# A change to a kernel

A Trainium2 kernel in raw Bass. Each change is traced through the code before it is run; then its result is given, and at the end why.

## The inputs

From the reference program:

~~~python
D_MODEL = 1024
BATCH = 1
SEQ = 512
DEPTH = 2
GRID_W = 64
CTX_LEN = 256
EPS = 1e-6
POOL_WINDOWS = (2, 4, 8, 16)
POOL_GROUPS = len(POOL_WINDOWS)
POOL_GROUP_DIM = D_MODEL // 8
POOL_WIDTH = POOL_GROUPS * POOL_GROUP_DIM
SGU_HEADS = 4
SGU_HEAD_DIM = D_MODEL // 8
SGU_WIDTH = SGU_HEADS * SGU_HEAD_DIM
CHUNK = 128
AB_IN = 2 * POOL_WIDTH + 3 * SGU_WIDTH
AB_MIX = POOL_WIDTH + SGU_WIDTH
FNET_HEADS = 4
FNET_HEAD_DIM = D_MODEL // 8
FNET_WIDTH = FNET_HEADS * FNET_HEAD_DIM
MLA_HEADS = 8
QK_NOPE = 64
QK_ROPE = 32
V_DIM = 64
Q_LORA = D_MODEL // 4
KV_LORA = D_MODEL // 8
MLA_WIDTH = MLA_HEADS * V_DIM
CD_IN = 2 * FNET_WIDTH + Q_LORA + KV_LORA + QK_ROPE + MLA_WIDTH
CD_MIX = FNET_WIDTH + MLA_WIDTH
ROPE_AXIS = QK_ROPE // 2
ROPE_BASE = 10000.0
Q_BLOCK = 128
ALPHA = (2 * DEPTH) ** 0.25
BETA = (8 * DEPTH) ** -0.25
N_EVEN = (DEPTH + 1) // 2
N_ODD = DEPTH // 2
DEPTH_2 = 1
MEM_LEN = 256
NEG_INF = -1e30
CONV_WIDTH = 512
CONV_KERNEL = 31
NSA_HEADS = 8
def setup_inputs(seed=0):
    out = dict(first_inputs(seed))
    for name, value in second_inputs(seed + 1).items():
        if name != "x":
            out[name + "_2"] = value
    return out
def setup_inputs(seed=0):
    import zlib
    import numpy as np
    out = dict(_drawn_inputs(seed))
    spreads = {}
    factors = {'ctx': 8.0,
     'c_ctx': 8.0,
     'ab_b_mod': 8.0,
     'ab_pool_scale': 8.0,
     'ab_sgu_b': 8.0,
     'ab_ln_b': 5.016,
     'cd_b_mod': 8.0,
     'cd_q_norm': 8.0,
     'cd_kv_norm': 8.0,
     'cd_w_q_up': 8.0,
     'cd_w_kv_up': 4.739,
     'cd_ln_b': 4.885,
     'mix_norm_g_2': 6.101,
     'conv_dw_b_2': 3.562,
     'conv_ln_g_2': 6.211,
     'conv_ln_b_2': 7.481,
     'cmp_pos_2': 8.0,
     'cmp_b1_2': 8.0,
     'cmp_b2_2': 8.0,
     'mem_q_norm_g_2': 8.0,
     'mem_kv_norm_g_2': 8.0,
     'peer_norm_g_2': 8.0,
     'peer_w_q_2': 4.14,
     'peer_sub_keys_2': 4.157,
     'peer_u_2': 4.603,
     'peer_v_2': 4.144,
     'final_norm_g_2': 2.823}
    for name, (base, spread) in spreads.items():
        noise = np.random.default_rng([zlib.crc32(name.encode()), seed]).standard_normal(out[name].shape)
        drawn = base * np.exp(spread * noise) if base else spread * noise
        out[name] = __import__('jax').numpy.asarray(drawn.astype(out[name].dtype))
    for name, factor in factors.items():
        out[name] = (out[name] * factor).astype(out[name].dtype)
    return out
~~~

## The kernel

This version passes the check below. Parts that the changes do not touch are left out, as marked.

~~~python
import numpy as np
import concourse.bass as bass
from concourse import mybir
from contextlib import ExitStack
D, L, LC, P = 1024, 512, 256, 128
T = L + LC
KC = D // P
EPS = 1e-6
ALPHA = 4 ** 0.25
NEG = -1e30
SEGS = [(0, L), (L, LC)]
POOL_WINDOWS = (2, 4, 8, 16)
HEADS, QK, DV = 8, 96, 64
N_CMP = 31
TAPS = 31
# ... lines 16 to 33 left out
VEC_SIZES = [("cond", 16), ("ab_b_mod", 24), ("cd_b_mod", 24), ("pool_scale", 4), ("ab_ln_g", 8), ("ab_ln_b", 8),
             ("cd_ln_g", 8), ("cd_ln_b", 8), ("q_norm", 2), ("kv_norm", 1), ("mix_g", 8), ("memq_g", 8),
             ("memkv_g", 8), ("peer_g", 8), ("conv_w", 4 * TAPS), ("conv_b", 4), ("conv_ln_g", 4), ("conv_ln_b", 4),
             ("cmp_b1", 2), ("cmp_b2", 1), ("inv_freq", 1), ("cmp_valid", 1), ("iota16", 16)]
N_VEC = sum(n for _, n in VEC_SIZES)
# ... lines 39 to 80 left out
def build(nc, a, out):
# ... lines 82 to 88 left out
    with ctx:
        def sem(name):
            return ctx.enter_context(nc.semaphore(name))
        KB = 256
        arena = ctx.enter_context(nc.sbuf_tensor("arena", [P, 195 * KB + 64], fp32))
        vec = ctx.enter_context(nc.sbuf_tensor("vec", [P, N_VEC], fp32))
# ... lines 95 to 98 left out
        extra = ctx.enter_context(nc.sbuf_tensor("extra", [P, 512], fp32))
# ... lines 100 to 112 left out
        vcol, at = {}, 0
        for name, n in VEC_SIZES:
            vcol[name] = at
            at += n
        def vc(name, i=0, n=1):
            return vec[:, vcol[name] + i:vcol[name] + i + n]
# ... lines 119 to 174 left out
        KS = area(120, L)
        KW = area(122, L)
        VSW = area(124, 4, 256)
        CMPW1 = area(128, 2, 16, P)
        UC = area(144, 4, L + TAPS - 1)
        CA = area(153, 4, L)
        CACC = area(161, 4, L)
# ... lines 182 to 225 left out
        PQW = area(128, 4, KC, P)
        SUBK = area(152, 16, P)
        PQ = area(168, 4, HL)
        S4 = area(172, 4, 256)
        SQB = area(32, 4, HL)
        SUMA = area(168, HL)
        SUMB = area(36, HL)
        VARB = area(37, HL)
        TMPB = area(38, HL)
        RSB = area(39, HL)
        DOTS = area(192, N_ROWS)
        GATES = NEWTON[:, 0:N_ROWS].rearrange("p (n k) -> p n k", k=16)
        IDX = NEWTON[:, N_ROWS:2 * N_ROWS].bitcast(i32).rearrange("p (n k) -> p n k", k=16)
        ROW = [area(kb, 2 * D) for kb in ROW_KB]
        FING = HNT[1]
        JUNK = HNT[0]
        LAST_G = HNT[2]
        W2 = area(88, 2, P)
        W2R = area(89, 2, P)
        CAND = area(90, 16, 16)
        CANDR = area(91, 256)
        EQ = area(92, 16, 16)
        DIAG = [area(93 + i / 2, P) for i in range(4)]
        mod_ab = sm(48).rearrange("p (c s) -> p c s", s=2)
        mod_cd = sm(48).rearrange("p (c s) -> p c s", s=2)
        cond = extra[:, 0:8 * 32].rearrange("p (k s) -> p k s", s=32)
        PART = extra[:, 0:512]
        sel = sm(2)
        FOLD = sm(P)
        stats = sm(24 * 6).rearrange("p (n s) -> p n s", s=6)
        mv = sm(48).rearrange("p (n s) -> p n s", s=2)
        sgu_rstd = sm(24)
        sgu_var = sm(24)
        sgu_tmp = sm(24)
        mx = sm(8)
        nmx = sm(8)
        rsum = sm(8)
        rinv = sm(8)
        gates_tok = sm(96).rearrange("p (t n) -> p t n", n=24)
        cmp_bias = sm(2)
        spare_col = sm(1)
        cmx = sm(8)
        csum = sm(8)
        tval = sm(32)
        tidx = sm(32).bitcast(u32)
        tidf = sm(32)
        best = sm(16)
        nbest = sm(1)
        pos = sm(16).bitcast(u32)
        pa = sm(16).bitcast(u32)
        pb = sm(16).bitcast(u32)
        paf = sm(16)
        pbf = sm(16)
        exf = sm(32)
        gexp = sm(16)
        gsum = sm(1)
        fold_g = sm(16).rearrange("p (k s) -> p k s", s=2)
        fold_b = sm(16).rearrange("p (k s) -> p k s", s=2)
        alpha_g = sm(8)
        alpha_b = sm(8)
        fsq = sm(4)
        frt = sm(4)
        ftmp = sm(4)
        eps_col = sm(1)
        last_sq = sm(2)
        last_var = sm(1)
        last_rstd = sm(1)
        bank_full = [sem(f"bank_full{b}") for b in range(8)]
        bank_free = [sem(f"bank_free{b}") for b in range(8)]
        w_full = [sem(f"w_full{s}") for s in range(RING + 2)]
        names = """w_used small_loaded inputs_loaded const_ready fold_ready dve_step cond_ready mod_ab_ready mod_cd_ready
# ... lines 297 to 303 stand in the diff
        S = {n: sem(n) for n in names}
        row_full = [sem(f"row_full{i}") for i in range(len(ROW_KB))]
        def bank(j, n=512, lo=0, p0=0, p1=P):
            return psum[p0:p1, j[0] * 512 + lo:j[0] * 512 + lo + n]
        def claim(pe, j):
            if j[1] > 1:
                pe.wait_ge(bank_free[j[0]], j[1] - 1)
        def done(ins, j):
            ins.then_inc(bank_full[j[0]], 1)
        def full(eng, j):
            eng.wait_ge(bank_full[j[0]], j[1])
        def freed(ins, j):
            ins.then_inc(bank_free[j[0]], 1)
        def read_out(eng, jobs):
            last = {}
            for b, n in jobs:
                last[b] = max(n, last.get(b, 0))
            for b, n in last.items():
                eng.wait_ge(bank_free[b], n)
        J = Jobs()
        j_mod_ab_rows = J.turn(4)
        j_mod_ab = J.turn(1)
        j_ab_tok = J.turn(12)
        j_ab_feat = J.turn(24)
        j_pool = J.turn(8)
        j_gate_rows = J.turn(2)
        j_poolw = J.turn(8)
        j_mod_cd_rows = J.turn(1)
        j_gate = J.turn(1)
        j_sgu = J.turn(8)
        j_mod_cd_rows += J.turn(3)
        mean_ab = J.turn(2)
        means = [j[0] for j in mean_ab]
        j_ab_out = J.turn(16, means)
        j_mod_cd_rows += J.turn(2, means)
        j_cd_lo = J.turn(1, means)
        j_part_ab = J.turn(1, means)
        j_cd_hi = J.turn(1, means)
        j_ln_ab = [mean_ab, J.turn(1, means)]
        j_part_ab += J.turn(1, means)
        j_ln_ab[1] += J.turn(1, means)
        j_cq = J.turn(2)
        j_ckv = J.turn(2)
        j_kr = J.turn(2)
        j_fin = J.turn(4)
        j_part_mem = J.turn(1)
        j_fg = J.turn(4)
        j_rms_mem = J.turn(1)
        j_dg = J.turn(4)
        j_lora = J.turn(3)
        j_dft1 = J.turn(8)
        j_dft2 = J.turn(4)
        j_fnet = J.turn(4)
        j_krr = J.turn(1)
        j_qup, j_qrr = J.turn(1), []
        for h in range(1, 8):
            j_qup += J.turn(1)
            j_qrr += J.turn(1)
        j_qrr += J.turn(1)
        j_kup = J.turn(8)
        j_vup = J.turn(6)
        N1 = 32
        j_s1 = [None] * N1
        j_pt1 = [None] * N1
        j_o1 = [None] * 4
        for i in range(N1):
            j_s1[i] = J.take(2 * (i % 2))
            j_pt1[i] = J.take(4)
            if i % 8 == 0:
                j_o1[i // 8] = J.take(6 + (i // 8) % 2)
        J.align()
# ... lines 375 to 453 left out
        def _(sp):
            sp.dma_start(vec[:, :], a["vec"]).then_inc(S["small_loaded"], 16)
# ... lines 456 to 486 left out
        def _(pe):
# ... lines 488 to 493 left out
            def feat(j, w, src, lo, n, m=P, ready=None):
                claim(pe, j)
                kc = KC
                for k in range(kc):
                    if ready is not None:
                        pe.wait_ge(S["h_ready"], ready + k + 1)
                    ins = mm(bank(j, n, p1=m), w[:, k, 0:m], src[:, k, lo:lo + n], start=(k == 0), stop=(k == kc - 1))
# ... lines 501 to 518 left out
            def release_block(job):
                pe.wait_ge(bank_full[job[0]], job[1])
                pe.sem_inc(S["w_used"], 1)
            def chunk_sum(job, src, n, count):
                claim(pe, job)
                pe.wait_ge(S["chunks_summed"], count)
                done(mm(bank(job, n), ones[:, :], src, start=True, stop=True), job)
            def output(name, jobs, src, segs):
                for c in range(8):
                    if c % 4 == 0:
                        w = weights(name, c // 4)
                    for s, (lo, n) in enumerate(segs):
                        feat(jobs[len(segs) * c + s], w[:, c % 4, :, :], src, lo, n)
                    if c % 4 == 3:
                        release_block(jobs[len(segs) * c + len(segs) - 1])
            def norm_sum(job, src, lo, n, kc, ready, r0):
                claim(pe, job)
                for k in range(kc):
                    pe.wait_ge(ready, r0 + k + 1)
                    ins = mm(bank(job, n), ones[:, :], src[:, k, lo:lo + n], start=(k == 0), stop=(k == kc - 1))
                done(ins, job)
            def norm_parts(job, src, lo, n, kc, ready, r0):
                claim(pe, job)
                for k in range(kc):
                    pe.wait_ge(ready, r0 + k + 1)
                    q = k % 4
                    ins = mm(bank(job, n, 0, 32 * q, 32 * q + 32), ones[:, 0:32], src[:, k, lo:lo + n],
                             start=(k < 4), stop=(k >= kc - 4))
                done(ins, job)
            def norm_total(job, part, n):
                read_out(pe, [part])
                claim(pe, job)
                done(mm(bank(job, n), FOLD[:, :], PART[:, 0:n], start=True, stop=True), job)
# ... lines 552 to 577 left out
            for g in range(4):
                for s, (tiles, first) in enumerate(((4, 0), (2, 4))):
                    j = j_pool[2 * g + s]
                    claim(pe, j)
                    for t in range(tiles):
                        src = [q for q in (t - 1, t, t + 1) if 0 <= q < tiles]
                        for q in src:
                            m = 3 if q == t - 1 else 4 if q == t + 1 else (0 if t == 0 else 2 if t == tiles - 1 else 1)
                            ins = mm(bank(j, P, t * P), A_tok[:, first + q, g * P:(g + 1) * P], POOLM[:, g, m, :],
                                     start=(q == src[0]), stop=(q == src[-1]))
# ... lines 588 to 713 left out
            def values1(i):
# ... lines 715 to 726 left out
                if qt == 3:
                    done(ins, jo)
                    pe.wait_ge(bank_full[jo[0]], jo[1])
                    pe.sem_inc(S["pt_used"], 1)
# ... lines 731 to 779 left out
            for t in range(4):
                if t == 2:
# ... lines 782 to 785 left out
                    for c, src in enumerate((KS, KW)):
                        claim(pe, j_kr2[c])
                        done(mm(bank(j_kr2[c]), RMAT[:, :], src[:, :], start=True, stop=True), j_kr2[c])
# ... lines 789 to 794 left out
            for kv in range(2):
                j = j_hid[kv]
                claim(pe, j)
                for lp in range(16):
                    src = KC2[:, kv, :, 2 * lp:2 * lp + 16 * (N_CMP - 1) + 1:16]
                    ins = mm(bank(j, 2 * N_CMP), CMPW1[:, kv, lp, :], src, start=(lp == 0), stop=(lp == 15))
# ... lines 801 to 814 left out
            def cmp_scores(jj, g):
# ... lines 816 to 818 left out
                else:
                    pe.wait_ge(S["cmp_first"], jj + 1)
# ... lines 821 to 824 left out
                if g == 0:
                    ins.then_inc(S["cmp_first"], 1)
                else:
                    done(ins, j)
            def cmp_transpose(jj):
                j = j_cpt[jj]
                claim(pe, j)
                pe.wait_ge(S["cmp_ready"], jj + 1)
# ... lines 833 to 837 left out
            def cmp_values(jj):
# ... lines 839 to 845 left out
                ins.then_inc(S["cmp_pt_used"], 1)
            def scores2(p):
                for i in (2 * p, 2 * p + 1):
                    claim(pe, j_s2[i])
                for i in (2 * p, 2 * p + 1):
# ... lines 851 to 853 left out
                    src = KW if br else KS
                    q = QR[r:r + 64, jj, qt * P:(qt + 1) * P]
                    done(mm(bank(j_s2[i], n), q, src[r:r + 64, 0:n], start=True, stop=True), j_s2[i])
# ... lines 857 to 864 left out
            def values2(p):
# ... lines 866 to 875 left out
                if last:
                    done(ins, jo)
                    pe.wait_ge(bank_full[jo[0]], jo[1])
                    pe.sem_inc(S["pt_used"], 1)
# ... lines 880 to 904 left out
            for p in range(32):
# ... lines 906 to 923 left out
                if p == 17:
                    norm_sum(j_ln_cv[0][0], CACC, 0, L, 4, S["conv_y"], 0)
# ... lines 926 to 930 left out
            pe.wait_ge(S["mix_conv"], 4)
# ... lines 932 to 995 left out
            def mem_o_step(s, first, last):
                for n in range(first, last):
                    c, k = divmod(n, KC)
# ... lines 999 to 1005 left out
                    if k == KC - 1:
                        done(ins, j)
                        if s == 1 and c % 4 == 3:
                            pe.wait_ge(bank_full[j[0]], j[1])
                            pe.sem_inc(S["mem_o_used"], 1)
# ... lines 1011 to 1013 left out
            def token_major(job, src, m0, t):
                claim(pe, job)
                for m in range(4):
                    ins = nc.tensor.transpose(bank(job, P, m * P), src[:, m0 + m, t * P:(t + 1) * P], ident[:, :])
                done(ins, job)
            def query_steps(hp, first, last):
# ... lines 1020 to 1022 left out
                for n in range(first, last):
                    p, k = divmod(n, KC)
# ... lines 1025 to 1029 left out
                if last == 2 * KC:
                    done(ins, j)
                    if hp % 2 == 1:
                        pe.wait_ge(bank_full[j[0]], j[1])
                        pe.sem_inc(S["pq_used"], 1)
            def key_scores(hp):
# ... lines 1036 to 1038 left out
                for m in range(4):
                    t, p = divmod(m, 2)
# ... lines 1041 to 1043 left out
            def weighted_rows(b):
                for i in BATCHES[b]:
                    n, e = divmod(i, 16)
# ... lines 1047 to 1059 left out
                    if last:
                        pe.wait_ge(bank_full[j_y[t][1][0]], j_y[t][1][1])
                        pe.sem_inc(S["row_used"], 1)
                    else:
                        ins.then_inc(S["row_used"], 1)
            def second_half(b):
# ... lines 1066 to 1077 left out
                if e + 5 <= b < e + 9:
                    t, q = divmod(b - e - 5, 2)
                    token_major(j_tx[1][b - e - 5], XB, 4 * q, t)
                if 92 <= b < 96:
                    t, q = divmod(b - 92, 2)
# ... lines 1083 to 1128 left out
        def _(act):
# ... lines 1130 to 1137 left out
            def part_out(job, n):
                copy_out(job, PART[:, 0:n], n)
            act.wait_ge(S["small_loaded"], 48)
            act.wait_ge(S["const_ready"], 1)
            fn(cond[:, :, 0:2], vc("cond", 0, 16).rearrange("p (k s) -> p k s", s=2), ACT.Silu).then_inc(S["cond_ready"], 1)
# ... lines 1143 to 1168 left out
            def squares(dst, src, lo, n, kc, ready=None, r0=0):
                for k in range(kc):
                    if ready is not None:
                        act.wait_ge(ready, r0 + k + 1)
                    fn(dst[:, k, lo:lo + n], src[:, k, lo:lo + n], ACT.Square).then_inc(S["squared"], 1)
# ... lines 1174 to 1217 left out
            for n in range(8):
                t, hp = divmod(n, 2)
# ... lines 1220 to 1257 left out
            for k in range(KC):
                act.wait_ge(S["scaled"], 16 + k + 1)
                fn(SQ[:, k, 0:L], X[:, k, 0:L], ACT.Square, bias=vc("cd_ln_b", k), scale=vc("cd_ln_g", k))\
# ... lines 1261 to 1287 left out
            act.wait_ge(S["conv_pad"], 1)
            full(act, j_kct[0])
            freed(fn(KCT[:, 0:N_CMP], bank(j_kct[0], N_CMP), ACT.Identity, bias=vc("cmp_b2")), j_kct[0])
            copy_out(j_vct[0], VCT[0:N_CMP, 0:64], 64, p1=N_CMP, free=False)
            copy_out(j_vct[0], VCT[64:64 + N_CMP, 64:P], 64, p0=64, p1=64 + N_CMP, lo=64)
            def cmp_exp(jj):
                act.wait_ge(S["cmp_shifted"], jj + 1)
                fn(PC[:, :, 0:N_CMP], PC[:, :, 0:N_CMP], ACT.Exp, scale=0.125).then_inc(S["cmp_exp"], 1)
            def cmp_pt(jj):
                if jj:
                    act.wait_ge(S["cmp_pt_used"], jj)
# ... lines 1299 to 1314 left out
            cmp_exp(0)
            for p in range(32):
# ... lines 1317 to 1323 left out
                if p % 8 == 3 and p < 24:
                    cmp_exp(p // 8 + 1)
# ... lines 1326 to 1329 left out
                if p == 18:
                    squares(SQ2, CACC, 0, L, 4, S["centered"], 24)
# ... lines 1332 to 1335 left out
                if p == 25:
                    for c in range(4):
                        act.wait_ge(S["scaled"], 24 + c + 1)
                        fn(CACC[:, c, :], CACC[:, c, :], ACT.Silu, bias=vc("conv_ln_b", c), scale=vc("conv_ln_g", c))\
                            .then_inc(S["mix_conv"], 1)
# ... lines 1341 to 1402 left out
            def diagonals(b):
                act.wait_ge(S["wgt_ready"], b + 1)
                for i in BATCHES[b]:
                    if i >= 4:
                        act.wait_ge(S["row_used"], i - 3)
                    n, e = divmod(i, 16)
# ... lines 1409 to 1416 left out
            def second_half(b):
# ... lines 1418 to 1434 left out
                if e + 8 <= b < e + 12:
                    t, q = divmod(b - e - 8, 2)
                    copy_out(j_tx[1][b - e - 8], HTT[2 + t][:, 512 * q:512 * q + 512])
                if 94 <= b < 98:
                    t, q = divmod(b - 94, 2)
# ... lines 1440 to 1493 left out
        def _(dve):
# ... lines 1495 to 1511 left out
            def modulation_sums(job, bias, dst, first, n):
                full(dve, job)
                ins = v.tensor_tensor(dst[:, first:first + n, :], bank(job, 2 * n).rearrange("p (c s) -> p c s", s=2),
                                      vc(bias, first, n).rearrange("p (c o) -> p c o", o=1).to_broadcast([P, n, 2]), ALU.add)
# ... lines 1516 to 1552 left out
            for i in range(8):
                g, s = divmod(i, 2)
# ... lines 1555 to 1559 left out
            for i in range(8):
                g, s = divmod(i, 2)
# ... lines 1562 to 1564 left out
                freed(v.scalar_tensor_tensor(out=GA[:, g, lo:lo + n], in0=bank(j, n), scalar=vc("pool_scale", g),
                                             in1=GA[:, g, lo:lo + n], op0=ALU.mult, op1=ALU.mult), j)
            modulation_sums(j_gate[0], "ab_b_mod", mod_ab, 16, 8)
            def gate_bias(i):
                h, s = divmod(i, 2)
# ... lines 1570 to 1573 left out
            for i in range(8):
                h, s = divmod(i, 2)
# ... lines 1576 to 1584 left out
            def add_chunk(dst, src, first):
                if summed[0]:
                    dve.wait_ge(S["chunks_summed"], summed[0])
                if first:
                    ins = v.tensor_copy(dst, src)
                else:
                    ins = v.tensor_tensor(dst, dst, src, ALU.add)
# ... lines 1592 to 1629 left out
            def rms_apply(rs, gain, src, dst, n, kc=KC):
                for k in range(kc):
                    v.scalar_tensor_tensor(out=dst[:, k, 0:n], in0=src[:, k, 0:n], scalar=vc(gain, k), in1=rs,
# ... lines 1633 to 1640 left out
            def per_chunk(name):
                return vc(name, 0, KC).rearrange("p (k o) -> p k o", o=1).to_broadcast([P, KC, 2])
# ... lines 1643 to 1645 left out
            v.tensor_scalar(alpha_g[:, :], vc("ab_ln_g", 0, KC), ALPHA, None, ALU.mult)
            link(v.tensor_scalar(alpha_b[:, :], vc("ab_ln_b", 0, KC), ALPHA, None, ALU.mult))
            dve.sem_inc(S["mod_cd_ready"], 1)
# ... lines 1649 to 1659 left out
            for k in range(KC):
                v.scalar_tensor_tensor(out=MEMT[:, k, :], in0=MEMT[:, k, :], scalar=vc("memkv_g", k), in1=RSM[:, :],
# ... lines 1662 to 1665 left out
            for c in range(2):
                v.scalar_tensor_tensor(out=CQ[:, c, :], in0=CQ[:, c, :], scalar=vc("q_norm", c), in1=RSQ[:, :],
                                       op0=ALU.mult, op1=ALU.mult).then_inc(S["lora_ready"], 1)
            for lo, n in SEGS:
                v.scalar_tensor_tensor(out=CKV[:, lo:lo + n], in0=CKV[:, lo:lo + n], scalar=vc("kv_norm"),
# ... lines 1671 to 1690 left out
                read_out(dve, [j])
            def row_max(i, j, n, scale):
                c = i % 8
                full(dve, j)
                link(v.reduce_max(mx[:, c:c + 1], bank(j, n), axis=AX))
                v.tensor_scalar(nmx[:, c:c + 1], mx[:, c:c + 1], -scale, None, ALU.mult).then_inc(S["p_max"], 1)
            def normalise(i, j, buf, gate=None):
                c = i % 8
                if j is not None:
                    read_out(dve, [j])
                link(v.reciprocal(rinv[:, c:c + 1], rsum[:, c:c + 1]))
                if gate is None:
                    v.tensor_scalar(buf, buf, rinv[:, c:c + 1], None, ALU.mult).then_inc(S["p_ready"], 1)
                else:
                    v.tensor_scalar(buf, buf, rinv[:, c:c + 1], gate, ALU.mult, ALU.mult).then_inc(S["p_ready"], 1)
            row_max(0, j_s1[0], T, QK ** -0.5)
            row_max(1, j_s1[1], T, QK ** -0.5)
            for i in range(N1):
                normalise(i, j_s1[i], PB[:, i % 2, :])
                if i + 2 < N1:
                    row_max(i + 2, j_s1[i + 2], T, QK ** -0.5)
                if i % 8 == 3 and i > 3:
                    j = j_o1[i // 8 - 1]
                    full(dve, j)
                    freed(v.tensor_tensor(DG[:, i // 8 - 1, :], bank(j), DG[:, i // 8 - 1, :], ALU.mult), j)
            j = j_o1[3]
            full(dve, j)
            freed(v.tensor_tensor(DG[:, 3, :], bank(j), DG[:, 3, :], ALU.mult), j)
            MAGIC = 1.5 * 2.0 ** 23
            TWO_PI = 2 * np.pi
            c1 = 6.28125
            c2 = float(np.float32(TWO_PI - c1))
            c3 = float(np.float32(TWO_PI - c1 - c2))
            PI = float(np.nextafter(np.float32(np.pi), np.float32(0)))
            dve.wait_ge(S["pos_loaded"], 16)
            link(v.tensor_copy(ANG[:, :], POSI[:, :]))
            link(v.tensor_scalar(ANG[:, :], ANG[:, :], vc("inv_freq"), None, ALU.mult))
            link(v.tensor_scalar(ANK[:, :], ANG[:, :], 1.0 / TWO_PI, MAGIC, ALU.mult, ALU.add))
            link(v.tensor_scalar(ANK[:, :], ANK[:, :], MAGIC, None, ALU.subtract))
            for c in (c1, c2, c3):
                link(v.scalar_tensor_tensor(out=ANG[:, :], in0=ANK[:, :], scalar=-c, in1=ANG[:, :], op0=ALU.mult, op1=ALU.add))
            v.tensor_scalar(ANG[:, :], ANG[:, :], PI, -PI, ALU.min, ALU.max).then_inc(S["angles"], 1)
            dve.wait_ge(S["angles"], 1)
            link(v.tensor_scalar(ANK[:, :], ANG[:, :], np.pi / 2, None, ALU.is_gt))
            link(v.scalar_tensor_tensor(out=ANK[:, :], in0=ANK[:, :], scalar=-TWO_PI, in1=ANG[:, :], op0=ALU.mult, op1=ALU.add))
            link(v.tensor_scalar(ANK[:, :], ANK[:, :], np.pi / 2, None, ALU.add))
            v.tensor_scalar(ANK[:, :], ANK[:, :], PI, -PI, ALU.min, ALU.max).then_inc(S["angles"], 1)
            dve.wait_ge(S["residual"], KC)
            for c in range(8):
                j = j_cd_out[c]
                full(dve, j)
                freed(v.scalar_tensor_tensor(out=X[:, c, 0:L], in0=bank(j), scalar=mod_cd[:, 16 + c, 0:1],
                                             in1=X[:, c, 0:L], op0=ALU.mult, op1=ALU.add), j)
                read_out(dve, [j])
                add_chunk(SUM2[:, :], X[:, c, 0:L], c == 0)
            read_out(dve, j_cd_out)
            center(j_ln_cd[0][0], X, 0, L, KC, D)
            invert(j_ln_cd[1][0], RS2[:, :], D)
            scale(RS2[:, :], X, 0, L, KC)
            for k in range(KC):
                dve.wait_ge(S["squared"], 24 + k + 1)
                v.tensor_scalar(X[:, k, 0:L], X[:, k, 0:L], vc("cd_ln_g", k), vc("cd_ln_b", k), ALU.mult, ALU.add)\
                    .then_inc(S["norm_ready"], 1)
            dve.wait_ge(S["norm_ready"], KC)
            invert(j_rms_mix[0], RS2[:, :], D)
            rms_apply(RS2[:, :], "mix_g", X, H, L)
            for kv in range(2):
                j = j_pos[kv]
                full(dve, j)
                freed(v.tensor_tensor(cmp_bias[:, kv:kv + 1], bank(j, 1), vc("cmp_b1", kv), ALU.add), j)
# ... lines 1761 to 1769 stand in the diff
                        if c == 0:
                            dve.wait_ge(S["uc_ready"], 4)
# ... lines 1772 to 1778 stand in the diff
                    if tap == TAPS - 1:
# ... lines 1780 to 1786 stand in the diff
                dst = QR[:, n_, :] if n_ < 4 else raw
                tmp = TMP2[:, n_ % 2, :]
                full(dve, j)
                link(v.tensor_tensor(tmp, bank(j), SIN[:, :], ALU.mult))
                link(v.tensor_tensor(dst, raw, COS[:, :], ALU.mult))
                freed(v.tensor_tensor(dst, dst, tmp, ALU.add), j)
                read_out(dve, [j])
            def cmp_shift(jj):
                j = j_cs[jj]
                full(dve, j)
                s3 = bank(j, 256).rearrange("p (t n) -> p t n", n=32)[:, :, 0:N_CMP]
                pc = PC[:, :, 0:N_CMP]
                if jj:
                    full(dve, j_cpt[jj - 1])
                v.tensor_tensor(pc[:, 0:4, :], s3[:, 0:4, :], CMASK[:, :, 0:N_CMP], ALU.add)
                freed(v.tensor_tensor(pc[:, 4:8, :], s3[:, 4:8, :], CMASK[:, :, 0:N_CMP], ALU.add), j)
                read_out(dve, [j])
                link(v.reduce_max(cmx[:, :], pc, axis=AX))
                v.tensor_tensor(pc, pc, cmx[:, :].rearrange("p (t o) -> p t o", o=1).to_broadcast([P, 8, N_CMP]),
                                ALU.subtract).then_inc(S["cmp_shifted"], 1)
            def cmp_normalise(jj):
                dve.wait_ge(S["cmp_exp"], jj + 1)
                link(v.reduce_sum(csum[:, :], PC[:, :, 0:N_CMP], axis=AX))
                link(v.reciprocal(csum[:, :], csum[:, :]))
                for g in range(2):
                    ins = v.tensor_tensor(csum[:, 4 * g:4 * g + 4], csum[:, 4 * g:4 * g + 4], gates_tok[:, :, 3 * (4 * g + jj)],
                                          ALU.mult)
                link(ins)
                for g in range(2):
                    ins = v.tensor_scalar(csum[:, 4 * g:4 * g + 1], csum[:, 4 * g:4 * g + 1], vc("cmp_valid"), None, ALU.mult)
                link(ins)
                v.tensor_tensor(PC[:, :, 0:N_CMP], PC[:, :, 0:N_CMP],
                                csum[:, :].rearrange("p (t o) -> p t o", o=1).to_broadcast([P, 8, N_CMP]), ALU.mult)\
                    .then_inc(S["cmp_ready"], 1)
            def masked_max(p):
                for i in (2 * p, 2 * p + 1):
                    c, n, j = i % 8, (ITEMS2[i][1] + 1) * P, j_s2[i]
                    full(dve, j)
                    freed(v.tensor_tensor_reduce(out=SM[:, i % 4, 0:n], in0=bank(j, n), in1=MASK[:, L - n:L], scale=1.0,
                                                 scalar=-3.0e38, op0=ALU.add, op1=ALU.max, accum_out=mx[:, c:c + 1]), j)
                c = 2 * p % 8
                read_out(dve, j_s2[2 * p:2 * p + 2])
                v.tensor_scalar(nmx[:, c:c + 2], mx[:, c:c + 2], -0.125, None, ALU.mult).then_inc(S["p_max"], 2)
            def weigh2(p):
                c = 2 * p % 8
                dve.wait_ge(S["p_exp"], 2 * p + 2)
                link(v.reciprocal(rinv[:, c:c + 2], rsum[:, c:c + 2]))
                for i in (2 * p, 2 * p + 1):
                    hh, qt, br = ITEMS2[i]
                    jj, g = HEAD2[hh]
                    at = 3 * (4 * g + jj) + 1 + br
                    buf = P2[:, i % 4, 0:(qt + 1) * P]
                    v.tensor_scalar(buf, buf, rinv[:, i % 8:i % 8 + 1], gates_tok[:, qt, at:at + 1], ALU.mult, ALU.mult)\
                        .then_inc(S["p_ready"], 1)
            read_out(dve, j_v2)
            dve.wait_ge(S["mask_loaded"], 16)
            masked_max(0)
            cmp_shift(0)
            masked_max(1)
            cmp_normalise(0)
            for p in range(32):
                weigh2(p)
                if p < 30:
                    masked_max(p + 2)
# ... lines 1851 to 1857 stand in the diff
                    j = j_o2[p // 8 - 1]
                    full(dve, j)
                    freed(v.tensor_copy(OATT[:, p // 8 - 1, :], bank(j)), j)
                if p == 17:
                    dve.wait_ge(S["conv_y"], 4)
                    center(j_ln_cv[0][0], CACC, 0, L, 4, 512)
                if p == 22:
                    variance(j_ln_cv[1][0], 512, L)
                if p == 23:
                    inverse(RS2[:, :], L)
                if p == 24:
                    scale(RS2[:, :], CACC, 0, L, 4)
            j = j_o2[3]
            full(dve, j)
            freed(v.tensor_copy(OATT[:, 3, :], bank(j)), j)
            for c in range(8):
                j = j_out2[c]
                full(dve, j)
                freed(v.tensor_tensor(X[:, c, 0:L], bank(j), X[:, c, 0:L], ALU.add), j)
                dve.wait_ge(S["squared"], 36 + c + 1)
                add_chunk(SUM2[:, :], SQ[:, c, 0:L], c == 0)
            invert(j_rms_mq[0], RSM2[:, :], D)
            for s in range(2):
                for k in range(KC):
                    v.scalar_tensor_tensor(out=HM[:, s, k, :], in0=X[:, k, HL * s:HL * s + HL], scalar=vc("memq_g", k),
                                           in1=RSM2[:, HL * s:HL * s + HL], op0=ALU.mult, op1=ALU.mult).then_inc(S["h_ready"], 1)
            counts["h"] += 2 * KC
            def row_max3(s, h):
                j = j_s3[s][h]
                c = 2 * (h % 4)
                full(dve, j)
                link(v.reduce_max(mx[:, c:c + 2], bank(j).rearrange("p (a b) -> p a b", a=2), axis=AX))
                v.tensor_scalar(nmx[:, c:c + 2], mx[:, c:c + 2], -0.0625, None, ALU.mult).then_inc(S["p_max"], 1)
            def normalise3(s, h):
                c = 2 * (h % 4)
                read_out(dve, [j_s3[s][h]])
                link(v.reciprocal(rinv[:, c:c + 2], rsum[:, c:c + 2]))
                for qt in range(2):
                    v.tensor_scalar(MP[:, h % 2, qt, :], MP[:, h % 2, qt, :], rinv[:, c + qt:c + qt + 1], None, ALU.mult)\
                        .then_inc(S["p_ready"], 1)
            for h in range(4):
                row_max3(0, h)
                normalise3(0, h)
            for c in range(8):
                j = j_mo[0][c]
                full(dve, j)
                freed(v.tensor_tensor(X[:, c, 0:HL], bank(j, HL), X[:, c, 0:HL], ALU.add), j)
                dve.wait_ge(S["squared"], 44 + c + 1)
                add_chunk(SUMA[:, :], SQA[:, c, :], c == 0)
            invert(j_rms_pe[0], RSA[:, :], D, HL)
            rms_apply(RSA[:, :], "peer_g", X, HA, HL)
            def second_half(b):
                for h in range(4):
                    if b == ATT_AT[h] + 2:
                        row_max3(1, h)
                    if b == ATT_AT[h] + 3:
                        normalise3(1, h)
                for c in range(8):
                    j = j_mo[1][c]
                    if b == MEM_O_END[c] + 2:
                        if c == 0:
                            dve.wait_ge(S["xb_ready"], KC)
                        full(dve, j)
                        freed(v.tensor_tensor(XB[:, c, :], bank(j, HL), XB[:, c, :], ALU.add), j)
                    if b == MEM_O_END[c] + 4:
                        dve.wait_ge(S["squared"], 52 + c + 1)
                        add_chunk(SUMB[:, :], SQB[:, c % 4, :], c == 0)
                e = MEM_O_END[7]
                j = j_rms_pe[1]
                if b == e + 6:
# ... lines 1928 to 1935 left out
                if e + 9 <= b < e + 11:
                    for k in range(4 * (b - e - 9), 4 * (b - e - 8)):
                        v.scalar_tensor_tensor(out=HB[:, k, :], in0=XB[:, k, :], scalar=vc("peer_g", k), in1=RSB[:, :],
# ... lines 1939 to 1970 left out
            def experts(n):
                for p, pf in enumerate((paf, pbf)):
                    chained(v.tensor_tensor(EQ[:, :, :], along_j(pf[:, :]), along_k(vc("iota16", 0, 16)), ALU.is_equal), n)
# ... lines 1974 to 1993 left out
            def weigh(b):
                i, k = BATCHES[b][0], len(BATCHES[b])
                n, e = divmod(i, 16)
# ... lines 1997 to 1999 left out
            def add_y(t):
# ... lines 2001 to 2005 left out
                dve.sem_inc(S["y_free"], 1)
# ... lines 2007 to 2031 left out
                        add_y(ITEM_TILE[n - 1])
                    if (n, q) == (20, 3):
                        dve.wait_ge(S["fin_loaded"], 16)
                        finish(0, 0, 2)
                    if (n, q) == (31, 4):
                        finish(1, 2, 3)
                    second_half(b)
            for q in range(2):
                half = slice(512 * q, 512 * q + 512)
                full(dve, j_y[3][q])
                v.tensor_tensor(HTT[3][:, half], HTT[3][:, half], bank(j_y[3][q]), ALU.add).then_inc(S["last_sum"], 1)
            for q in range(2):
                half = slice(512 * q, 512 * q + 512)
                dve.wait_ge(S["last_sum"], q + 1)
                v.tensor_tensor(LAST_G[:, half], HTT[3][:, half], FING[:, half], ALU.mult).then_inc(S["last_gain"], 1)
            dve.wait_ge(S["last_root"], 2)
            link(v.scalar_tensor_tensor(out=fsq[:, 3:4], in0=last_sq[:, 1:2], scalar=1.0 / D, in1=last_var[:, :],
                                        op0=ALU.mult, op1=ALU.add))
            link(newton_small(frt[:, 3:4], last_rstd[:, :], fsq[:, 3:4], ftmp[:, 3:4]))
            dve.sem_inc(S["fin_sqrt"], 1)
            dve.wait_ge(S["last_gain"], 2)
            v.tensor_scalar(HTT[3][:, 0:512], LAST_G[:, 0:512], frt[:, 3:4], None, ALU.mult).then_inc(S["fin_ready"], 1)
        @block.gpsimd
        def _(pool):
            g = nc.gpsimd
            def load(dst, name, ready):
                pool.dma_start(dst, a[name]).then_inc(S[ready], 16)
            def flat2(x):
                return x.rearrange("p a b -> p (a b)")
            def flat3(x):
                return x.rearrange("p a b c -> p (a b c)")
            pool.wait_ge(S["h1_dve"], KC)
            load(flat3(POOLM[:, :, :, :]), "pool_band", "ab_const_loaded")
            load(flat2(POOLW[:, :, :]), "pool_w", "ab_const_loaded")
            load(flat2(SGUW[:, :, :]), "sgu_w", "ab_const_loaded")
            load(flat2(SGUB[:, :, :]), "sgu_b", "ab_const_loaded")
            load(flat2(WQUP[:, :, :]), "w_q_up", "mla_const_loaded")
            load(WKVUP[:, :], "w_kv_up", "mla_const_loaded")
            load(flat2(ROPE[:, :, :]), "rope", "mla_const_loaded")
            load(RROT[:, :], "rope_swap", "mla_const_loaded")
            load(DFTC[:, :], "dft_c", "fft_const_loaded")
            for c in range(4):
                read_out(pool, j_ab_feat[8 + 2 * c:10 + 2 * c] + j_ab_feat[16 + 2 * c:18 + 2 * c])
                g.tensor_tensor(GB[:, c, :], U1[:, c, :], GB[:, c, :], ALU.mult).then_inc(S["ug_ready"], 1)
                pool.wait_ge(S["ug_ready"], c + 1)
                pool.wait_ge(S["ab_const_loaded"], 64)
                g.tensor_tensor(U1[:, c, :].rearrange("p (t i) -> p t i", i=P), GB[:, c, :].rearrange("p (t i) -> p t i", i=P),
                                SGUB[:, c, :].rearrange("p (o i) -> p o i", o=1).to_broadcast([P, 6, P]), ALU.mult)\
                    .then_inc(S["ug_biased"], 1)
            full(pool, j_ab_out[14])
            full(pool, j_ab_out[15])
            load(flat3(DFTL[:, :, :, :]), "dft_l", "fft_const_loaded")
            for s in range(2):
                full(pool, j_ln_ab[0][s])
            load(flat3(FNETW[:, :, :, :]), "fnet_w", "fft_const_loaded")
            pool.wait_ge(S["h_ready"], 16)
            pool.dma_start(MEMT, a["mem"].rearrange("p (k m) -> p k m", k=KC)).then_inc(S["mem_loaded"], 16)
            read_out(pool, j_krr + j_kr)
            full(pool, j_dft2[3])
            for h in range(8):
                g.tensor_copy(KT[64:96, h, :], KR[0:32, :]).then_inc(S["k_rope_ready"], 1)
            full(pool, j_o1[3])
            load(POSI[:, :], "positions", "pos_loaded")
            for dst, name in ((flat3(CMPW1[:, :, :, :]), "cmp_w1"), (flat2(CMASK[:, :, :]), "cmp_mask"),
                              (RMAT[:, :], "nsa_swap"), (flat2(CMPW2[:, :, :]), "cmp_w2"), (flat2(CPOS[:, :, :]), "cmp_pos")):
                load(dst, name, "nsa_const_loaded")
            full(pool, j_cd_out[7])
            g.memset(KCT[:, :], 0.0)
            g.memset(UC[:, :, 0:TAPS - 1], 0.0).then_inc(S["conv_pad"], 1)
            read_out(pool, j_ca + j_cb)
            for c in range(4):
# ... lines 2103 to 2108 stand in the diff
            for c in range(KC):
                g.tensor_copy(XB[:, c, :], X[:, c, HL:L]).then_inc(S["xb_ready"], 1)
            pool.wait_ge(S["xb_ready"], KC)
            read_out(pool, j_tx[0])
            for i in range(N_ROWS):
                n, e = divmod(i, 16)
                if e == 0:
                    pool.wait_ge(S["idx_ready"], n + 1)
                if ROW_BEFORE[i] is not None:
                    pool.wait_ge(S["row_used"], ROW_BEFORE[i] + 1)
                else:
                    kb = ROW_KB[ROW_PLACE[i]]
                    if kb in (40, 160):
                        full(pool, j_o3[1][3])
                    elif kb == 80 or kb < 32:
                        pool.wait_ge(S["w_used"], N_RING - 2)
                    elif kb in (176, 184):
                        pool.wait_ge(S["mem_o_used"], 2)
                    elif kb in (32, 112):
                        pool.wait_ge(S["h_ready"], 56)
                        read_out(pool, j_tx[1])
                    elif kb == 96:
                        full(pool, j_sc[7])
                g.indirect_dma_start(out=ROW[ROW_PLACE[i]][:, :], out_offset=None, in_=a["peer_uv"],
                                     in_offset=bass.IndirectOffsetOnAxis(ap=IDX[:, n, e:e + 1], axis=0))\
                 .then_inc(row_full[ROW_PLACE[i]], 16)
def chunks(w):
    n = w.shape[1] // 512
    return w.reshape(KC, P, n, 4, P).transpose(2, 1, 3, 0, 4).reshape(n, P, 4 * KC * P)
def columns(v):
    return v.reshape(-1, P).T
def pad(w, n):
    return np.concatenate([w, np.zeros((w.shape[0], n - w.shape[1]), w.dtype)], axis=1)
def constants():
    f = np.float32
    t = np.arange(L)
    band = np.zeros((P, 4, 5, P), f)
    for g, w in enumerate(POOL_WINDOWS):
        lo, hi = np.clip(t - w // 2, 0, L), np.clip(t + w - w // 2, 0, L)
        m = ((t[None, :] >= lo[:, None]) & (t[None, :] < hi[:, None])) / (hi - lo)[:, None] - np.eye(L)
        for i, (o, s) in enumerate(((0, 0), (1, 1), (3, 3), (1, 0), (0, 1))):
            band[:, g, i, :] = m[o * P:(o + 1) * P, s * P:(s + 1) * P].T
    ac = 2 * np.pi * (np.outer(np.arange(P), np.arange(P)) % P) / P
    al = 2 * np.pi * (np.outer(t, t) % L) / L
    dft_c = np.concatenate([np.cos(ac), -np.sin(ac)], axis=1) / np.sqrt(L * P)
    dft_l = np.stack([np.cos(al), np.sin(al)])[:, :, 0:HL + 1].reshape(2, 4, P, HL + 1).transpose(2, 0, 1, 3)
    inv = (np.float32(10000.0) ** (-np.arange(0, 16, 2, dtype=f) / 16)).astype(f)
    rope = np.zeros((P, 2, L), f)
    swap = np.zeros((P, 32), f)
    for base in (0, 64):
        for i in range(32):
            angle = ((t // 64) if i < 16 else (t % 64)).astype(f) * inv[i % 8]
            rope[base + i, 0], rope[base + i, 1] = np.cos(angle), np.sin(angle)
            first = i % 16 < 8
            swap[base + (i + 8 if first else i - 8), i] = -1.0 if first else 1.0
    nsa_swap = np.zeros((P, P), f)
    inv_freq = np.zeros((P, 1), f)
    for g in range(2):
        for i in range(16):
            first = i < 8
            nsa_swap[64 * g + (i + 8 if first else i - 8), 64 * g + i] = -1.0 if first else 1.0
            inv_freq[64 * g + i] = np.float32(500000.0) ** np.float32(-(i % 8) * 2.0 / 16)
    q = np.arange(P)
    mask = np.concatenate([np.zeros((P, L - P)), np.where(q[None, :] <= q[:, None], 0.0, NEG)], axis=1)
    ends = np.arange(32) * 16 + 31
    cmp_mask = np.where(ends[None, None, :] <= (q[:, None] + P * np.arange(4)[None, :])[:, :, None], 0.0, NEG)
    return {"pool_band": band.reshape(P, -1), "dft_c": dft_c.astype(f), "dft_l": dft_l.reshape(P, -1).astype(f),
            "rope": rope.reshape(P, -1), "rope_swap": swap, "nsa_swap": nsa_swap, "inv_freq": inv_freq,
            "mask": mask.astype(f), "cmp_mask": cmp_mask.reshape(P, -1).astype(f),
            "cmp_valid": (q >= 31).astype(f)[:, None], "iota16": np.tile(np.arange(16, dtype=f), (P, 1)),
            "ident": np.eye(P, dtype=f)}
def kernel(**inputs):
# ... lines 2181 to 2213 left out
    vecs = {
# ... lines 2215 to 2221 left out
        "conv_w": i["conv_dw_w_2"][0].reshape(TAPS, 4, P).transpose(2, 1, 0).reshape(P, 4 * TAPS),
        "conv_b": columns(i["conv_dw_b_2"][0]), "conv_ln_g": columns(i["conv_ln_g_2"][0]),
# ... lines 2224 to 2227 left out
    arrays = {
        "weights": np.concatenate([chunks(m) for m in mats], axis=0),
        "vec": np.concatenate([vecs[n] for n, _ in VEC_SIZES], axis=1),
# ... lines 2231 to 2258 left out
~~~

## The check

Each version is built for the chip and then run in the instruction-level simulator with its race detector on. The run must end, and the outputs must be finite and agree with the reference within bounds. A version can fail by a data race, a semaphore race, a deadlock, NaN or inf, wrong values, a read of memory that it has not written, or a refusal by the build. The simulator fills memory that was never written with NaN and refuses most reads of bytes that still belong to an earlier tile.

## Change 1, to the kernel above

~~~diff
--- before.py
+++ after.py
@@ -297,7 +297,7 @@
             h1_dve h1_act x_scaled sgu_stats sgu_var sgu_sqrt vn_ready ug_ready ab_const_loaded residual
             centered squared rstd_ready scaled norm_ready h_ready fft_const_loaded mla_const_loaded
             lora_sq lora_ready k_rope_ready p_max p_ready pt_used nsa_const_loaded pos_loaded angles cos_sin rooted
-            uc_ready conv_pad conv_tap conv_y cmp_exp cmp_first cmp_ready cmp_pt_used mix_conv
+            uc_ready conv_pad conv_tap conv_y pool_tap pool_y cmp_exp cmp_first cmp_ready cmp_pt_used mix_conv
             mem_loaded mem_sq mem_ready subk_loaded fin_loaded idx_ready select_step topk_max topk_exp u_dotted
             gelu_done wgt_ready diag_ready y_full y_free fin_sq fin_sqrt fin_ready
             out_stored pq_full pq_used mem_o_used xb_ready chunks_summed last_sum last_sq last_root last_gain sgu_biased ug_biased row_used p_exp cmp_shifted mask_loaded""".split()
@@ -1761,9 +1761,9 @@
             conv = [0]
             def conv_taps(n):
                 for _ in range(n):
-                    if conv[0] == 4 * TAPS:
+                    if conv[0] == 3 * TAPS:
                         return
-                    tap, c = divmod(conv[0], 4)
+                    tap, c = divmod(conv[0], 3)
                     src = UC[:, c, tap:tap + L]
                     w = vec[:, vcol["conv_w"] + c * TAPS + tap:vcol["conv_w"] + c * TAPS + tap + 1]
                     if tap == 0:
@@ -1772,7 +1772,7 @@
                             dve.wait_ge(S["conv_pad"], 1)
                         ins = v.tensor_scalar(CACC[:, c, :], src, w, vc("conv_b", c), ALU.mult, ALU.add)
                     else:
-                        dve.wait_ge(S["conv_tap"], conv[0] - 3)
+                        dve.wait_ge(S["conv_tap"], conv[0] - 2)
                         ins = v.scalar_tensor_tensor(out=CACC[:, c, :], in0=src, scalar=w, in1=CACC[:, c, :],
                                                      op0=ALU.mult, op1=ALU.add)
                     conv[0] += 1
@@ -1780,7 +1780,7 @@
                         ins.then_inc(S["conv_y"], 1)
                     else:
                         ins.then_inc(S["conv_tap"], 1)
-            conv_taps(4 * TAPS - 32)
+            conv_taps(3 * TAPS - 16)
             dve.wait_ge(S["cos_sin"], 2)
             for n_, j in enumerate(j_qr2 + j_kr2):
                 raw = QN[:, n_, :] if n_ < 4 else (KS, KW)[n_ - 4][:, :]
@@ -1851,7 +1851,10 @@
                 if p % 8 == 2 and p < 24:
                     cmp_shift(p // 8 + 1)
                 if p < 16:
-                    conv_taps(2)
+                    conv_taps(1)
+                if p == 16:
+                    dve.wait_ge(S["pool_y"], 1)
+                    dve.sem_inc(S["conv_y"], 1)
                 if p % 8 == 4 and p < 24:
                     cmp_normalise(p // 8 + 1)
                 if p % 8 == 1 and p > 1:
@@ -2103,6 +2106,15 @@
                 g.tensor_tensor(UC[:, c, TAPS - 1:], CA[:, c, :], SB2[:, c, :], ALU.mult).then_inc(S["uc_ready"], 1)
             pool.wait_ge(S["uc_ready"], 4)
             load(MASK[:, :], "mask", "mask_loaded")
+            for tap in range(TAPS):
+                src = UC[:, 3, tap:tap + L]
+                w = vec[:, vcol["conv_w"] + 3 * TAPS + tap:vcol["conv_w"] + 3 * TAPS + tap + 1]
+                if tap == 0:
+                    ins = g.tensor_scalar(CACC[:, 3, :], src, w, vc("conv_b", 3), ALU.mult, ALU.add)
+                else:
+                    pool.wait_ge(S["pool_tap"], tap)
+                    ins = g.scalar_tensor_tensor(out=CACC[:, 3, :], in0=src, scalar=w, in1=CACC[:, 3, :], op0=ALU.mult, op1=ALU.add)
+                ins.then_inc(S["pool_y" if tap == TAPS - 1 else "pool_tap"], 1)
             full(pool, j_mq[0][3])
             load(flat2(SUBK[:, :, :]), "sub_keys", "subk_loaded")
             read_out(pool, j_out2)
~~~

### Trace

1. Hunks in order.
   - Names: adds semaphores `pool_tap` and `pool_y`.
   - DVE `conv_taps`: limit falls from 4·31 to 3·31 and divisor from 4 to 3, so the function covers chunks c = 0..2 of UC and CACC.
   - The `conv_tap` wait moves from `conv[0] - 3` to `conv[0] - 2`.
   - The initial burst changes from 124−32 = 92 to 93−16 = 77 taps.
   - In the pair loop there is one tap per p instead of two, and at p = 16 a wait on `pool_y` is followed by `dve.sem_inc(S["conv_y"], 1)`.
   - Pool: 31 new instructions on UC[:, 3] and CACC[:, 3] after the mask load.

2. Does DVE issue every tap of its three chunks? There are 77 before the loop and one for each p = 0..15, so 93 = 3·31. The last three, n = 90, 91, 92, are tap 30 for c = 0, 1, 2 and are issued at p = 13, 14, 15. The early return is not needed before that. Each of the three takes the `tap == TAPS - 1` branch and increments `conv_y`, giving 3.

3. Is each accumulation on DVE ordered behind its predecessor? Instruction n on chunk c reads what n−3 wrote. Non-final instruction k raises `conv_tap` to k+1, so n−3 gives n−2, which is the new wait.
   - First trip: n = 3 (tap 1, c 0) waits for 1.
   - Middle trip: n = 45 (tap 15, c 0) waits for 43, raised by n = 42.
   - Last: n = 92 waits for 90; non-final taps number 90, the last being n = 89, which is the predecessor.

   The counts meet exactly.

4. Pool's chain. Tap 0 increments `pool_tap` to 1; tap 1 waits for 1; tap 15 waits for 15; tap 30 waits for 30, and taps 0..29 give exactly 30. Tap 30 increments `pool_y` once to 1. `pool_tap` and `pool_y` have a single incrementing engine. Each CACC[:, 3] read-modify-write therefore has a completion wait before it, which the Trainium skill (GPSIMD Engine Reference) asks for when a Pool instruction reads across cores. Here every partition also stays on its own core.

5. Are the UC bytes Pool reads written and complete? Columns 30..541 of chunk 3 come from Pool's own product, incrementing `uc_ready`, and `pool.wait_ge(S["uc_ready"], 4)` stands before the mask load. Columns 0..29 come from `g.memset(UC[:, :, 0:TAPS - 1], 0.0).then_inc(S["conv_pad"], 1)`. Pool does not wait for `conv_pad` itself. The memset precedes the four products on the same queue. The skill states that queue is strict FIFO and that each core does its share of one instruction before the next, with an instruction's completion joining all cores. The fourth product's completion therefore covers the memset on every core. ACT's use of KCT after `conv_pad` leans on the same fact, since the KCT memset carries no increment. The last window is 30..541, inside the width 542.

6. Operands. `w` is a [P, 1] column of `vec`, at 3·31 + tap within the 124 conv columns, and `vc("conv_b", 3)` is the fourth of four. `vec` is loaded by SP at the start under `small_loaded`. Does Pool have an order behind that load? It waits for `h1_dve` and later for products of ACT and DVE work. ACT waits for `small_loaded` at 48 before its first function, and Pool's `read_out(pool, j_ca + j_cb)` follows ACT or DVE reads that come long after. The order carries transitively. All operands are in SBUF and fp32, so the PSUM prohibition is not touched. The Trainium skill names no rule against a tensor-scalar or scalar-tensor-tensor form on GPSIMD, but it also does not list that form among the common operations. This remains an unproved point against the build, not a finding.

7. Is CACC[:, 3] free when Pool begins? CACC is at 161 KiB with four 2 KiB chunks, so chunk 3 is 167..169. Previously DVE's first write came after `j_pos` was full, `uc_ready` 4 and its own earlier work. Pool has `uc_ready` 4 and the read-out of `j_ca`, `j_cb`. Those jobs presumably multiply H, the result of `rms_apply(RS2[:, :], "mix_g", X, H, L)`, so DVE's norm work lies before them. The change drops the direct wait for `j_pos` and the two small `cmp_bias` adds before the first write of chunk 3. The area of CPOS is left out, so an overlap with 167..169 cannot be ruled out from print; CMPW1 is at 128..144 and clear. CA at 153..161 and UC at 144..152.47 are also clear of chunk 3.

8. Does the explicit `dve.sem_inc` on `conv_y` race with the three engine increments? A sequencer increment can overtake an unfinished engine instruction, as the PSUM page warns. If it fired while n = 92 was running, PE's wait for 3 could be met by the wrong increment. Between n = 92 (p = 15) and the increment at p = 16 stands `weigh2(16)`, with `link(v.reciprocal(...))`, and `masked_max(18)` with `read_out(dve, ...)`. The body of `link` is left out, but its uses before dependent reads show it waits for the instruction's completion. DVE is strict FIFO, so n = 92 has completed by then. `conv_y` is 3 before the fourth increment on every schedule.

9. Does value 4 cover Pool's data? The DVE sequencer passes `pool_y` ≥ 1 first, which tap 30 raises on completion, then increments. PE's `norm_sum(j_ln_cv[0][0], CACC, 0, L, 4, S["conv_y"], 0)` waits for 1, 2, 3, 4 in turn, with chunk k covered at k+1. DVE waits for 4 at p = 17 before `center`. ACT's squares follow `centered`. Every printed reader is behind the handoff.

10. Can DVE's wait at p = 16 hang? Pool's taps wait only for `pool_tap`. Before them Pool needs `uc_ready` and the earlier read-outs, none of which needs DVE's pair loop. `mask_loaded`, which DVE needs before `masked_max(0)`, is issued before the taps. PE's p = 17 norm needs `conv_y` 4, and DVE's p = 16 iteration gets its scores from earlier jobs: `masked_max(18)` runs before the pool wait in the same iteration. PE work ahead of that does not depend on `conv_y`, as far as printed. No cycle appears.

11. Reuse of UC and CACC afterwards. SUBK at 152..160 overlaps the last 0.47 KiB of UC, which is chunk 3's tail. The load is issued by Pool after `full(pool, j_mq[0][3])`; that job depends on X after `j_out2`, on the normalised convolution and so on `pool_y`. An asynchronous DMA thus cannot overtake tap 30. SUMA at 168 overlaps CACC chunk 3, but DVE writes it only after out2 has been consumed. PQ at 168 comes later still.

12. Values: per chunk the taps, order, bias and operators are the same fp32 sequence. DVE and Pool write disjoint chunks of CACC, and both only read UC. Shared-port contention costs time, not correctness.

13. Weighing: semaphore counts, handoff and reuse close. What remains open is builder acceptance of `g.scalar_tensor_tensor` and the hidden location of CPOS. The riskiest new access is Pool's write of CACC[:, 3] followed by PE's read; it is closed by `dve.wait_ge(S["pool_y"], 1)` before the increment of `conv_y`. The forecast is that the version will pass.

Verdict before the run: it passes the check (chance of passing: 77 in 100).

### Result

The version was refused by the build.

~~~text
ValueError: I-15638: Engine Pool is invalid for TensorScalarPtr instruction. Must be DVE. A scalar_tensor_tensor runs only on the Vector engine (DVE), and the compiler refuses the program. Use nc.vector.scalar_tensor_tensor
  line 2268, in kernel: build(nc, aps, out)
  line 2057, in build: @block.gpsimd
  line 2116, in _: ins = g.scalar_tensor_tensor(out=CACC[:, 3, :], in0=src, scalar=w, in1=CACC[:, 3, :], op0=ALU.mult, op1=ALU.add)
~~~

## Trying a fix

Step 6 left open whether the build takes this form on Pool, and I-15638 settles it: the refused call is line 2116, the `g.scalar_tensor_tensor` in the change's `else` branch, which must run on DVE. Nothing else printed calls it on `g`. Pool needs a separate multiply and add.

~~~diff
--- before.py
+++ after.py
@@ -2113,6 +2113,8 @@
                     ins = g.tensor_scalar(CACC[:, 3, :], src, w, vc("conv_b", 3), ALU.mult, ALU.add)
                 else:
-                    pool.wait_ge(S["pool_tap"], tap)
-                    ins = g.scalar_tensor_tensor(out=CACC[:, 3, :], in0=src, scalar=w, in1=CACC[:, 3, :], op0=ALU.mult, op1=ALU.add)
+                    pool.wait_ge(S["pool_tap"], 2 * tap - 1)
+                    g.tensor_scalar(PART[:, :], src, w, None, ALU.mult).then_inc(S["pool_tap"], 1)
+                    pool.wait_ge(S["pool_tap"], 2 * tap)
+                    ins = g.tensor_tensor(CACC[:, 3, :], CACC[:, 3, :], PART[:, :], ALU.add)
                 ins.then_inc(S["pool_y" if tap == TAPS - 1 else "pool_tap"], 1)
             full(pool, j_mq[0][3])
~~~

Tap 0 gives 1; tap t multiplies after 2t-1 and adds after 2t, so tap 30 waits for 59 and 60 before `pool_y`. Every read and overwrite of `PART` follows its predecessor's completion. `tensor_scalar` at tap 0 came before the refused call. The main risk is `PART`: its printed uses are early norm totals, and a left-out use during the taps would race, though that seems unlikely. Faults behind the refusal remain possible. Chance of passing: 77 in 100.

The patched version passed the check.

The run confirms that the build takes the multiply and the add on Pool, that `pool_tap` closes through 59 and 60, and that `PART` raised no race; it was not run on a chip. That `PART` was free rested on left-out lines. The patch cures the fault and keeps chunk 3 on Pool. It gives up the fused form: 30 calls become 60, with `PART` as scratch.

## Why change 1 failed

The rule is one of opcode and engine: the fused `scalar_tensor_tensor` exists on the Vector engine alone. It comes from the build's message; the printed code only agrees with it. The build stops at the call, so no order of events matters. Before the change, taps 1 to 30 of chunk 3 were issued as `v.scalar_tensor_tensor` in `conv_taps`, where the same form is legal.

On a chip. The build refuses this version, so no program exists and nothing reaches a chip.

The trace in hindsight. Step 6 came to the deciding point but did not settle it. It called the missing listing of the form "an unproved point against the build, not a finding", and step 13 then forecast a pass over it, which was wrong. The printed code gave a hint: every other printed `scalar_tensor_tensor` is on `v`, while the earlier Pool computes are `g.tensor_tensor`, `g.tensor_copy` and `g.memset`. That is suggestive, not a proof; the rule itself had to be known.

Step 5 holds. Consecutive Pool instructions are not a barrier between cores, and the step does not rely on one: each core does its share of the memset before its share of the products, and the fourth product's completion waits for all eight cores. The patched version passed with no wait of Pool on `conv_pad` added.

Step 11's overlap is counted rightly: UC takes 4·542·4 = 8672 bytes from 144 KiB and ends at 152.47 KiB, so 0.47 KiB is shared.

To carry over. When work moves from the Vector engine to Pool, check each instruction form for legality on Pool before tracing its semaphores; `scalar_tensor_tensor` is refused there, while `tensor_scalar` and `tensor_tensor` were accepted in this kernel.
